# A change to a kernel

A Trainium2 kernel in Tile. Each change is traced through the code before it is run; then its result is given, and at the end why.

## The inputs

From the reference program:

~~~python
D_MODEL = 1024
BATCH = 1
SEQ = 1024
DEPTH = 1
GRID_W = 64
CTX_LEN = 256
RET_HEADS = 4
RET_DK = 128
RET_DV = 128
RET_CHUNK = 128
GLA_HEADS = 4
GLA_DK = 64
GLA_DV = 128
GLA_RANK = 16
GLA_TAU = 16.0
GLA_CHUNK = 64
RET_WIDTH = RET_HEADS * RET_DV
GLA_WIDTH = GLA_HEADS * GLA_DV
D_MIX = RET_WIDTH + GLA_WIDTH
D_FF = 2816
N_MOD = 9
ROPE_BASE = 10000.0
EPS = 1e-6
IN_WIDTHS = (RET_HEADS * RET_DK, RET_HEADS * RET_DK, RET_WIDTH, RET_WIDTH,
             GLA_HEADS * GLA_DK, GLA_HEADS * GLA_DK, GLA_WIDTH, GLA_WIDTH, GLA_RANK, GLA_RANK)
IN_COLS = sum(IN_WIDTHS)
IN_SPLITS = tuple(int(v) for v in np.cumsum(IN_WIDTHS)[:-1])
kernel_name = "hybrid_retention_gla_macaron_dit"
~~~

The reference program's inputs, by name, type and shape:

~~~text
x: float32 [1, 1024, 1024]
c: float32 [1, 1024]
ctx: float32 [1, 256, 1024]
c_ctx: float32 [1024]
ada_w: float32 [1, 1024, 9216]
ada_b: float32 [1, 9216]
norm1_w: float32 [1, 1024]
ffn1_w1: float32 [1, 1024, 2816]
ffn1_w3: float32 [1, 1024, 2816]
ffn1_w2: float32 [1, 2816, 1024]
norm2_w: float32 [1, 1024]
w_in: float32 [1, 1024, 3616]
ret_decay_f: float32 [1, 4]
ret_decay_b: float32 [1, 4]
ret_norm_w: float32 [1, 512]
gla_gate_w_f: float32 [1, 16, 256]
gla_gate_b_f: float32 [1, 256]
gla_gate_w_b: float32 [1, 16, 256]
gla_gate_b_b: float32 [1, 256]
gla_norm_w: float32 [1, 512]
w_out: float32 [1, 1024, 1024]
norm3_w: float32 [1, 1024]
ffn2_w1: float32 [1, 1024, 2816]
ffn2_w3: float32 [1, 1024, 2816]
ffn2_w2: float32 [1, 2816, 1024]
final_norm_w: float32 [1024]
~~~

## The kernel

This version passes the check below. Parts that the changes do not touch are left out, as marked.

~~~python
from contextlib import ExitStack
import numpy as np
import concourse.bass as bass
import concourse.tile as tile
from concourse import mybir
from concourse._compat import with_exitstack
F32 = mybir.dt.float32
F32R = mybir.dt.float32r
AF = mybir.ActivationFunctionType
ALU = mybir.AluOpType
PSUM = bass.MemoryType.PSUM
P = 128
D = 1024
KD = D // P
DFF = 2816
NF = DFF // P
LAT = 1024
CTX = 256
EPS = 1e-6
TGS = ((0, 512), (512, 512), (1024, 256))
ALLTG = (0, 1, 2)
LATTG = (0, 1)
class Trunk:
    def __init__(self, ctx, tc, I, out):
        self.tc, self.nc, self.I, self.out = tc, tc.nc, I, out
        self.ctx = ctx
        self.uid = 0
        self.cp = ctx.enter_context(tc.tile_pool(name="cp", bufs=1))
        self.hp = ctx.enter_context(tc.tile_pool(name="hp", bufs=1))
        self.mixd = self.nc.dram_tensor("mixd", (D, LAT), F32, kind="Internal").ap()
        self.xd = self.nc.dram_tensor("xd", (D, LAT), F32, kind="Internal").ap()
        for n, s in (("cgk", (256, CTX)), ("crk", (512, CTX)), ("cgv", (CTX, 512)), ("crv", (CTX, 512)), ("s0g", (4, P, P)),
                     ("s0r", (4, P, 2, P))):
            setattr(self, n, self.nc.dram_tensor(n, s, F32, kind="Internal").ap())
    def n(self, base):
        self.uid += 1
        return f"{base}_{self.uid}"
    def tile(self, pool, shape, dtype, tag, bufs=1):
        return pool.tile(shape, dtype, tag=tag, name=self.n(tag), bufs=bufs)
    def split(self, src, hi, lo, eng=None):
        nc = self.nc
        nc.scalar.activation(hi, src, AF.Copy)
        (eng or nc.vector).tensor_tensor(out=lo, in0=src, in1=hi.bitcast(F32), op=ALU.subtract)
    def load_w(self, src, pool=None, eng=None):
        nc = self.nc
        wc, nraw, nw = self.ring
        n = src.shape[1]
        raw = self.tile(self.wp, [P, wc], F32, "raw", nraw)[:, :n]
        hi = self.tile(pool or self.wp, [P, wc], F32R, "whi", 1 if pool else nw)[:, :n]
        lo = self.tile(pool or self.wp, [P, wc], F32R, "wlo", 1 if pool else nw)[:, :n]
        with self.tc.high_priority(offset=0 if eng else WPRI):
            nc.sync.dma_start(raw, src)
            self.split(raw, hi, lo, eng)
        return hi, lo
    def mm3(self, ps, wa, xa, start, stop):
        nc = self.nc
        nc.tensor.matmul(ps, wa[0], xa[0], start=start, stop=False)
        nc.tensor.matmul(ps, wa[0], xa[1], start=False, stop=False)
        nc.tensor.matmul(ps, wa[1], xa[0], start=False, stop=stop)
    def consts(self, cond):
        nc, I, cp = self.nc, self.I, self.cp
        self.cols = self.tile(cp, [P, I["cols"].shape[1]], F32, "cols")
        nc.sync.dma_start(self.cols, I["cols"])
        cond()
        self.ones = self.tile(cp, [P, P], F32, "ones")
        nc.vector.memset(self.ones, 1.0)
        self.mhalf = self.tile(cp, [P, 8], F32, "mhalf")
        nc.vector.memset(self.mhalf, -0.5)
        self.ident = self.tile(cp, [P, P], F32, "ident")
    def cond(self):
        self.mod = [self.tile(self.cp, [P, 72], F32, "modl"), self.tile(self.cp, [P, 40], F32, "modc")]
        self.cs = [self.cond_row("c")]
    def cond_row(self, name):
        nc = self.nc
        t = self.tile(self.dp, [P, D], F32, "cond" + name)
        for o in (0, 512):
            nc.sync.dma_start(t[:, o:o + 512], self.I[name][:, o:o + 512].broadcast_to([P, 512]))
            nc.scalar.activation(t[:, o:o + 512], t[:, o:o + 512], AF.Silu)
        return t
    def mod_col(self, j, ctxs, pool=None):
        nc = self.nc
        hs = []
        q = 512 if pool is None else D
        for o in range(0, D, q):
            t = self.tile(self.dp, [P, 512], F32, "ada", 3) if pool is None else self.tile(pool, [P, D], F32, "ada", 2)
            nc.sync.dma_start(t, self.I["adaT"][j, :, o:o + q])
            hs.append((o, t))
        w = {1: "norm1_w", 4: "norm2_w", 7: "norm3_w"}.get(j // 8)
        for s in ctxs:
            m = self.mod[s][:, j:j + 1]
            for o, t in hs:
                junk = self.tile(self.dp, [P, 512], mybir.dt.bfloat16, "junk", 1) if pool is None else t
                nc.vector.tensor_tensor_reduce(out=junk, in0=t, in1=self.cs[s][:, o:o + q], scale=1.0,
                                               scalar=m if o else self.col("ada_b")[:, j:j + 1],
                                               op0=ALU.mult, op1=ALU.add, accum_out=m)
            if w:
                nc.vector.tensor_scalar(out=m, in0=m, scalar1=1.0, scalar2=self.col(w)[:, j % 8:j % 8 + 1],
                                        op0=ALU.add, op1=ALU.mult)
            elif j // 8 in (2, 8):
                nc.vector.tensor_scalar(out=m, in0=m, scalar1=0.5, scalar2=None, op0=ALU.mult)
    def mcol(self, m, s=0):
        return self.mod[s][:, 8 * m:8 * m + 8]
    def col(self, name):
        o, n = COLS[name]
        return self.cols[:, o:o + n]
    def scr(self, pool, tag, bufs=2):
        if self.small:
            return self.tile(pool, [P, CTX], F32, {"nacc": "ghi2", "nrb": "ghi2"}.get(tag, "glo2"), 2)
        return self.tile(pool, [P, 512], F32, tag, bufs)
    def rstd(self, xk, n, pool, eng=None, one=False):
        nc = self.nc
        nb = n // P
        acc = self.scr(pool, "nacc", 1)
        for k in range(KD):
            if k == 0:
                nc.scalar.activation(acc[:, :n], xk[k], AF.Square)
            else:
                sq = self.scr(pool, "nsq")
                nc.scalar.activation(sq[:, :n], xk[k], AF.Square)
                (eng or nc.vector).tensor_tensor(out=acc[:, :n], in0=acc[:, :n], in1=sq[:, :n], op=ALU.add)
        ps = self.psN()
        for b in range(nb):
            nc.tensor.matmul(ps[:, b:b + 1], acc[:, b * P:(b + 1) * P], self.ones[:, 0:1], start=True, stop=True)
        r = self.tile(pool, [P, 8], F32, "nr", 2)
        nc.vector.tensor_scalar(out=r[:, :nb], in0=ps[:, :nb], scalar1=1.0 / D, scalar2=EPS, op0=ALU.mult, op1=ALU.add)
        nc.gpsimd.tensor_tensor(out=r[:, :nb], in0=r[:, :nb], in1=self.mhalf[:, :nb], op=ALU.pow)
        pr = ps if one else self.psN()
        for b in range(nb):
            dg = self.tile(pool, [P, P], F32, "ndiag", 1 if self.small else 2)
            nc.vector.tensor_scalar(out=dg, in0=self.ident, scalar1=r[:, b:b + 1], scalar2=None, op0=ALU.mult)
            nc.tensor.matmul(pr[:, b * P:(b + 1) * P], self.ones, dg, start=True, stop=True)
        rb = self.scr(pool, "nrb")
        nc.scalar.copy(rb[:, :n], pr[:, :n])
        return rb[:, :n]
    def norm_k(self, tg, k, a, b, rb, pool):
        nc = self.nc
        n = TGS[tg][1]
        t = self.scr(pool, "nt")[:, :n]
        hi, lo = self.h[tg][k]
        nc.vector.scalar_tensor_tensor(out=t, in0=self.x[tg][k], scalar=a[:, k:k + 1], in1=rb, op0=ALU.mult, op1=ALU.mult)
        nc.scalar.activation(hi, t, AF.Identity, bias=b[:, k:k + 1])
        nc.vector.scalar_tensor_tensor(out=lo, in0=t, scalar=b[:, k:k + 1], in1=hi.bitcast(F32), op0=ALU.add,
                                       op1=ALU.subtract)
    def norm_mod(self, tg, a, b, pool):
        rb = self.rstd(self.x[tg], TGS[tg][1], pool)
        for k in range(KD):
            self.norm_k(tg, k, a, b, rb, pool)
    def alloc_h(self, tgs, pool):
        for tg in tgs:
            n = TGS[tg][1]
            self.h[tg] = [(self.tile(pool, [P, n], F32R, f"hh{tg}{k}"), self.tile(pool, [P, n], F32R, f"hl{tg}{k}"))
                          for k in range(KD)]
    def ffn(self, w1, w3, w2, gates, tgs, last, pool, ws, first, between=None, done=None, after=None, prep=None, tick=None):
        nc, I = self.nc, self.I
        g = {}
        def s1(ps, tg):
            n = TGS[tg][1]
            s = self.tile(pool, [P, 512], F32, "silu", 3)
            nc.scalar.activation(s[:, :n], ps[:, :n], AF.Silu)
            return s
        def s3(ps, s, f, tg):
            n = TGS[tg][1]
            nc.vector.tensor_tensor(out=s[:, :n], in0=s[:, :n], in1=ps[:, :n], op=ALU.mult)
            hi = self.tile(pool, [P, n], F32R, f"ghi{tg}", 2)
            lo = self.tile(pool, [P, n], F32R, f"glo{tg}", 2)
            self.split(s[:, :n], hi, lo)
            g[f, tg] = (hi, lo)
        def Y(fs, order, after=None):
            w = [self.load_w(I[w2][f]) for f in fs]
            for tg, o, n in order:
                for m in range(KD):
                    ps = self.psB()
                    for i, f in enumerate(fs):
                        self.mm3(ps[:, :n], [t[:, m * P:(m + 1) * P] for t in w[i]], [t[:, o:o + n] for t in g[f, tg]],
                                 i == 0, i == len(fs) - 1)
                    x = self.x[tg][m][:, o:o + n]
                    nc.vector.scalar_tensor_tensor(out=x, in0=ps[:, :n], scalar=gates[int(tg == 2)][:, m:m + 1],
# ... lines 178 to 182 left out
        def H(w, tg):
            ps = self.psB() if tg == 2 else self.psA()
            self.proj(w, tg, ps)
            return ps
        def pair(f, tgs):
            w = self.load_w(I[w1][f])
            ss = {tg: s1(H(w, tg), tg) for tg in tgs}
            w = self.load_w(I[w3][f])
            for tg in tgs:
                s3(H(w, tg), ss[tg], f, tg)
        rng = lambda tgs: [(tg, 0, TGS[tg][1]) for tg in tgs]
        def first_k(pss, ids, tg, k):
            for i in ids:
                self.mm3(pss[i], self.wslice(ws[i], k), self.h[tg][k], k == 0, k == KD - 1)
        for tg in first:
            pss = [self.psB() if tg else self.psA() for _ in range(4)]
# ... lines 199 to 211 left out
        for f in range(2, NF, 2):
            w = self.load_w(I[w1][f])
            ss = {tg: s1(H(w, tg), tg) for tg in cur}
            if f > 2 and prev:
                Y(prev, rng(cur))
            w = self.load_w(I[w3][f])
            for tg in cur:
                s3(H(w, tg), ss[tg], f, tg)
            if between:
                between(f)
            if f == 2:
                Y(prev, rng(cur))
# ... lines 224 to 236 left out
    def first_w(self, w1, w3, pool, eng=None):
        I = self.I
        return [self.load_w(I[n][f], pool if (n, f) == (w3, 1) else None, eng) for f in range(2) for n in (w1, w3)]
    def load_x(self, pools, tgs, ks=tuple(range(KD))):
        nc, I = self.nc, self.I
        for tg in tgs:
            o, n = TGS[tg]
            self.x.setdefault(tg, [])
            for k in ks:
                t = self.tile(pools[tg], [P, n], F32, f"x{tg}{k}")
                src = I["xT"][k * P:(k + 1) * P, o:o + n] if tg < 2 else I["ctxT"][k * P:(k + 1) * P, :]
                nc.sync.dma_start(t, src)
                self.x[tg].append(t)
    def pe_order(self):
        return self.tc.manual_schedule(engines={mybir.EngineType.PE})
    def lg_setup(self):
        nc, I, cp = self.nc, self.I, self.cp2
        x = self.tile(cp, [P, 8], F32, "lgx")
        nc.sync.dma_start(x, I["decay"].broadcast_to([P, 8]))
        e = self.tile(cp, [P, 8], F32, "lge")
        nc.vector.memset(e, float(np.e))
        u = self.tile(cp, [P, 8], F32, "lgu")
        nc.vector.tensor_scalar(out=u, in0=x, scalar1=-1.0, scalar2=None, op0=ALU.mult)
        nc.vector.tensor_tensor(out=u, in0=u, in1=x, op=ALU.min)
        nc.gpsimd.tensor_tensor(out=u, in0=e, in1=u, op=ALU.pow)
        t = self.tile(cp, [P, 8], F32, "lgt")
        nc.vector.tensor_scalar(out=t, in0=u, scalar1=2.0, scalar2=None, op0=ALU.add)
# ... lines 264 to 270 left out
        nc.vector.tensor_tensor(out=e, in0=e, in1=u, op=ALU.mult)
        nc.vector.tensor_scalar(out=x, in0=x, scalar1=0.0, scalar2=None, op0=ALU.min)
        nc.vector.scalar_tensor_tensor(out=x, in0=e, scalar=-2.0, in1=x, op0=ALU.mult, op1=ALU.add)
        self.lg = x
        self.kd = {}
        for i, (nm, s, pos) in enumerate((("f", 0, 2), ("f0", 0, 3), ("b", 4, 0), ("b1", 4, 1))):
            t = self.tile(cp, [P, 4], F32, "kd" + nm)
# ... lines 278 to 281 left out
        self.cdec = self.tile(cp, [P, 8], F32, "cdec")
        nc.scalar.activation(self.cdec, x, AF.Exp, scale=float(P))
    def mix_setup(self):
        nc, I, cp = self.nc, self.I, self.cp2
        self.tab = self.tile(cp, [P, POSC + 4], F32, "tab")
        nc.sync.dma_start(self.tab, I["tab"])
        self.lg_setup()
        self.wg = self.tile(cp, [64, 4 * P], F32, "wg")
# ... lines 290 to 294 left out
        self.p89Tc = self.tile(cp, [32, CTX], F32, "p89Tc")
        self.p89T = {}
    def masks(self, pool):
        nc = self.nc
        self.msk = {}
        for i, h in enumerate((2, 4, 8, 16)):
            t = self.tile(pool, [P, P], F32, "mskf", 1)
            nc.sync.dma_start(t, self.I["lvlmask"][i])
            m = self.tile(pool, [P, P], mybir.dt.uint8, f"msk{h}")
# ... lines 304 to 306 left out
        for h in (1, 2, 4, 8, 16):
            self.zq[h] = [self.tile(pool, [P, 512], F32, f"z{n}{h}") for n in "qk"]
            for t in self.zq[h]:
                nc.gpsimd.memset(t, 0.0)
    def wslice(self, w, k):
        return [t[:, k * P:(k + 1) * P] for t in w]
    def proj(self, w, tg, ps, ks=tuple(range(KD))):
        n = TGS[tg][1]
        for k in ks:
            self.mm3(ps[:, :n], self.wslice(w, k), self.h[tg][k], k == ks[0], k == ks[-1])
    def load_v(self, pr, gla, tgs):
        if gla and pr == 0 and tgs == (2,):
            src, per, width = self.I["wgv0c"], 3, 288
        elif gla and pr == 0:
            src, per, width = self.I["wgv0"], 4, 288
        else:
            src, per, width = (self.I["wgv1"] if gla else self.I["wrv"][pr]), 4, 256
        ws = [self.load_w(src[i]) for i in range(src.shape[0])]
        return lambda k: [t[:, (k % per) * width:(k % per + 1) * width] for t in ws[k // per]], width
    def proj_v(self, pr, gla, tgs, vt, pool, dst=None):
        nc = self.nc
        wk, width = self.load_v(pr, gla, tgs)
        for tg in tgs:
# ... lines 330 to 332 left out
            for c in range(n // P):
                ps = self.psA()
                for k in range(KD):
                    hh = [t[:, c * P:(c + 1) * P] for t in self.h[tg][k]]
                    self.mm3(ps[:, :width], hh, wk(k), k == 0, k == KD - 1)
                if dst is None:
                    nc.scalar.copy(vt[:, 4 * tg + c, :], ps[:, :256])
                else:
                    t = self.tile(pool, [P, 512], F32, "silu", 3)[:, :256]
                    nc.scalar.copy(t, ps[:, :256])
                    nc.sync.dma_start(dst[c * P:(c + 1) * P, pr * 256:(pr + 1) * 256], t)
                if width > 256:
                    r = self.tile(pool, [P, 32], F32, "p89", 2)
                    nc.scalar.copy(r, ps[:, 256:288])
                    nc.tensor.transpose(pT[:32, c * P:(c + 1) * P], r, self.ident)
            if width > 256:
                if tg == 2:
                    nc.scalar.copy(self.p89Tc, pT[:32, :n])
                else:
                    if tg == 0:
                        t = self.tile(pool, [64, n], F32, "p89T", 1)
                    self.p89T[tg] = t[32 * tg:32 * tg + 32]
                    nc.scalar.copy(self.p89T[tg], pT[:32, :n])
    def psA(self):
        return self.tile(self.pp, [P, 512], F32, "psa", 4)
    def psB(self):
        return self.tile(self.pp, [P, 512], F32, "psb", 4)
    def dup(self, dst, src, u, n):
        nc = self.nc
        s = src[64 * u:64 * u + 64, :n]
        nc.sync.dma_start(dst[0:64, :n], s)
        nc.sync.dma_start(dst[64:128, :n], s)
    def gates(self, h, p89T, n, pool, step, X, wo=0):
# ... lines 366 to 370 left out
        nc.scalar.activation(a[:, :n], zp[:, :n], AF.Abs, bias=bias)
        nc.vector.tensor_scalar(out=gm[:, :n], in0=zp[:, :n], scalar1=bias, scalar2=0.0, op0=ALU.add, op1=ALU.min)
        nc.scalar.activation(a[:, :n], a[:, :n], AF.Exp, scale=-1.0)
        nc.scalar.activation(a[:, :n], a[:, :n], AF.Ln, bias=1.0)
        nc.vector.tensor_tensor(out=gm[:, :n], in0=gm[:, :n], in1=a[:, :n], op=ALU.subtract)
        for o in range(0, n, P):
            nc.vector.tensor_tensor_scan(X[:, o:o + P], self.ones, gm[:, o:o + P], X[:, o - 1:o] if o % step else 0.0,
                                         ALU.mult, ALU.add)
        return gm
    def ctx_gla(self, h, pool):
        nc = self.nc
# ... lines 382 to 387 left out
        X, E = self.t2(pool)[:, :n], self.t2(pool)[:, :n]
        gm = self.gates(h, self.p89Tc, n, pool, CTX, X)
        T = self.tile(pool, [P, 1], F32, "cT", 2)
        nc.vector.tensor_scalar(out=T, in0=X[:, n - 1:n], scalar1=1.0 / 16, scalar2=None, op0=ALU.mult)
        nc.vector.tensor_tensor(out=X[64:128], in0=X[64:128], in1=gm[64:128, :n], op=ALU.subtract)
        nc.scalar.activation(E[0:64], X[0:64], AF.Exp, bias=T[0:64], scale=-1.0 / 16)
        nc.scalar.activation(E[64:128], X[64:128], AF.Exp, scale=1.0 / 16)
        nc.vector.tensor_tensor(out=E, in0=E, in1=kd, op=ALU.mult)
        pt = self.psB()
# ... lines 397 to 427 left out
    def ctx_k(self, pool):
        nc, I = self.nc, self.I
        def feat(src, dst):
            w = self.load_w(src)
            ps = self.psB()
            self.proj(w, 2, ps)
            t = self.tile(pool, [P, 512], F32, "silu", 3)
            nc.scalar.copy(t[:, :CTX], ps[:, :CTX])
            nc.sync.dma_start(dst, t[:, :CTX])
# ... lines 437 to 440 left out
    def ctx_v(self, pool):
        for pr in range(2):
            self.proj_v(pr, True, (2,), None, pool, self.cgv)
        for pr in range(2):
            self.proj_v(pr, False, (2,), None, pool, self.crv)
    def t2(self, pool):
        return self.tile(pool, [P, 512], F32, "t2", NT2)
    def gate_proj(self, wsrc, pool):
        nc = self.nc
        w = self.load_w(wsrc)
        out = []
        for tg in LATTG:
            ps = self.psA()
            self.proj(w, tg, ps)
            t = self.tile(pool, [P, 512], F32, "sg", 4)
            nc.scalar.activation(t, ps, AF.Silu)
            out.append(t)
        return out
    def finish(self, on, tg, wcol, sg, hb, pool):
        nc = self.nc
# ... lines 461 to 463 left out
        if sg is None:
            t = self.tile(pool, [P, 512], F32, "qk", 8)
            nc.scalar.activation(t, pt, AF.Copy, scale=wcol)
            self.late[hb, tg] = t
        else:
            mx = self.t2(pool)
            nc.vector.scalar_tensor_tensor(out=mx, in0=pt, scalar=wcol, in1=sg[tg], op0=ALU.mult, op1=ALU.mult)
            nc.sync.dma_start(self.mixd[hb * P:(hb + 1) * P, tg * 512:(tg + 1) * 512], mx)
    def pow_half(self, r, ss, scale):
        nc = self.nc
        n = r.shape[1]
        nc.vector.tensor_scalar(out=r, in0=ss, scalar1=scale, scalar2=EPS, op0=ALU.mult, op1=ALU.add)
        nc.gpsimd.tensor_tensor(out=r, in0=r, in1=self.mhalf[:, :n], op=ALU.pow)
    def gla_proj_pair(self, pr, pool):
        nc, I = self.nc, self.I
        vt = self.tile(pool, [P, 8, 256], F32, "vt", 2)
        self.proj_v(pr, True, LATTG, vt, pool)
        qk = []
        for nm in ("wgq", "wgk"):
            w = self.load_w(I[nm][pr])
            for tg in LATTG:
                ps = self.psA()
                self.proj(w, tg, ps)
                t = self.tile(pool, [P, 512], F32, "qk", 8)
                nc.scalar.activation(t, ps, AF.Copy, scale=0.125 if nm == "wgq" else 1.0)
                qk.append(t)
        return vt, qk[:2], qk[2:]
    def ret_proj(self, h, pool):
        nc, I = self.nc, self.I
        out = {}
        ws = [self.load_w(I[nm][h]) for nm in ("wrq", "wrk")]
        for tg in LATTG:
            rope = self.tile(pool, [P, 2, 512], F32, "rope", 1)
            nc.sync.dma_start(rope, I["rope"][:, :, tg * 512:(tg + 1) * 512])
            for i in range(2):
                ps = self.psA()
                self.proj(ws[i], tg, ps)
                raw = self.tile(pool, [P, 512], F32, "rq", 1)
                nc.scalar.activation(raw, ps, AF.Copy, scale=1.0 if i else float(P) ** -0.5)
                sw = self.tile(pool, [P, 512], F32, "rs", 1)
                for a in range(4):
                    nc.sync.dma_start(sw[32 * a:32 * a + 32], raw[32 * (a ^ 1):32 * (a ^ 1) + 32])
                t = self.tile(pool, [P, 512], F32, "qk", 8)
# ... lines 507 to 509 left out
                out[i, tg] = t
        return [out[0, tg] for tg in LATTG], [out[1, tg] for tg in LATTG]
    def gla_gates(self, h, tg, pool):
        nc = self.nc
        L = self.tile(pool, [P, 512], F32, "L", 2)
# ... lines 515 to 519 left out
        g = self.t2(pool)
        nc.vector.tensor_scalar(out=g, in0=zp, scalar1=bias, scalar2=0.0, op0=ALU.add, op1=ALU.min)
        nc.scalar.activation(a, a, AF.Exp, scale=-1.0)
        nc.scalar.activation(a, a, AF.Ln, bias=1.0)
        nc.vector.tensor_tensor(out=g, in0=g, in1=a, op=ALU.subtract)
        src, o, n = g, 0, 256
        while n >= 4:
            v = src.rearrange("p (n t) -> p n t", t=2)
            nc.gpsimd.tensor_tensor(out=L[:, o:o + n], in0=v[:, :, 0], in1=v[:, :, 1], op=ALU.add)
            src, o, n = L[:, o:o + n], o + n, n // 2
        nc.scalar.activation(g, g, AF.Exp, scale=1.0 / 16)
        nc.scalar.activation(L[:, :508], L[:, :508], AF.Exp, scale=1.0 / 16)
        return g, L
    def gla_mix(self, h, vt, qp, kp, sg, pool):
        nc = self.nc
# ... lines 535 to 539 left out
        for tg in LATTG:
            A[tg], B[tg] = self.tile(pool, [P, 512], F32, f"A{tg}"), self.tile(pool, [P, 512], F32, f"B{tg}")
# ... lines 542 to 544 left out
        for hs in (1, 2, 4, 8, 16, 32, 64):
            blk = lambda t: t.rearrange("p (n t) -> p n t", t=2 * hs)
            lo, hi = slice(0, hs), slice(hs, 2 * hs)
            for tg in LATTG:
                a, bb = A[tg], B[tg]
                if hs <= 16:
                    ql, kl = self.zq[hs]
                    if hs == 1:
                        nc.scalar.activation(blk(ql)[f, :, lo], blk(a)[f, :, lo], AF.Copy, scale=2.0)
                        nc.scalar.activation(blk(ql)[b, :, hi], blk(bb)[b, :, hi], AF.Copy, scale=2.0)
                        nc.vector.tensor_tensor(out=a[f], in0=a[f], in1=g[tg][f], op=ALU.mult)
                        nc.gpsimd.tensor_tensor(out=bb[b], in0=bb[b], in1=g[tg][b], op=ALU.mult)
                    nc.vector.tensor_copy(blk(ql)[f, :, hi], blk(a)[f, :, hi])
                    nc.scalar.copy(blk(ql)[b, :, lo], blk(bb)[b, :, lo])
# ... lines 559 to 561 left out
                    for c in range(4):
                        s = slice(c * P, (c + 1) * P)
                        nc.tensor.matmul(ps[:, s], kl[:, s], ql[:, s], start=True, stop=True)
                    if hs == 16:
                        big[tg] = ps
                    elif hs == 1:
                        sc[tg] = self.tile(pool, [P, 512], F32, "sc", 2)
                        nc.scalar.copy(sc[tg], ps)
                    else:
                        nc.vector.copy_predicated(c3(sc[tg]), self.msk[hs].unsqueeze(1).to_broadcast([P, 4, P]), c3(ps))
                else:
                    for o in range(0, 512, 2 * hs):
                        r = o % P
                        l, m, e = slice(o, o + hs), slice(o + hs, o + 2 * hs), o + 2 * hs
                        nc.tensor.matmul(big[tg][r:r + hs, m], bb[f, l], a[f, m], start=True, stop=True)
                        nc.tensor.matmul(big[tg][r + hs:r + 2 * hs, l], a[b, m], bb[b, l], start=True, stop=True)
                if hs == 1:
                    e = g[tg]
                else:
                    o = 512 - 1024 // hs
                    e = L[tg][:, o:o + 512 // hs]
                e = e.rearrange("p (n t) -> p n t", t=2)
                bc = lambda i: e[:, :, i:i + 1].to_broadcast([P, 256 // hs, hs])
                nc.vector.tensor_tensor(out=blk(a)[:, :, hi], in0=blk(a)[:, :, hi], in1=bc(0), op=ALU.mult)
                nc.gpsimd.tensor_tensor(out=blk(bb)[:, :, lo], in0=blk(bb)[:, :, lo], in1=bc(1), op=ALU.mult)
        S = self.tile(pool, [P, 16, P], F32, "S", 1)
        nc.sync.dma_start(S[f, 0, :], self.s0g[h, f, :])
        nc.sync.dma_start(S[b, 7, :], self.s0g[h, b, :])
        psU = []
        for tg in LATTG:
# ... lines 592 to 602 left out
            for c in range(4):
                nc.tensor.matmul(pu[:, c * P:(c + 1) * P], kt[:, c * P:(c + 1) * P],
                                 vt[:, 4 * tg + c, u * P:(u + 1) * P], start=True, stop=True)
            psU.append(pu)
        U = lambda sl, c: psU[c // 4][sl, (c % 4) * P:(c % 4 + 1) * P]
        eT = lambda sl, c: L[c // 4][sl, 504 + c % 4:505 + c % 4]
# ... lines 609 to 612 left out
        for tg in LATTG:
# ... lines 614 to 621 left out
            ss = self.tile(pool, [P, 4], F32, "ss", 2)
            nc.vector.tensor_reduce(out=ss, in_=c3(sq), axis=mybir.AxisListType.X, op=ALU.add)
            r = self.tile(pool, [P, 4], F32, "rr", 2)
            self.pow_half(r, ss, 1.0 / P)
            on = self.t2(pool)
            for c in range(4):
                s = slice(c * P, (c + 1) * P)
                nc.scalar.activation(on[:, s], po[:, s], AF.Copy, scale=r[:, c:c + 1])
            self.finish(on, tg, self.col("gla_norm_w")[:, h:h + 1], sg, 4 + h, pool)
    def ret_mix(self, h, vt, q, k, sg, pool):
# ... lines 632 to 634 left out
        dec = self.tile(pool, [P, 4, P], F32, "dec", 1)
        lf, lb = self.lg[:, h:h + 1], self.lg[:, 4 + h:5 + h]
        for i, l in ((0, lf), (1, lb), (2, lf), (3, lb)):
            nc.scalar.activation(dec[:, i, :], tab(i), AF.Exp, scale=l)
        nc.vector.tensor_tensor(out=dec[:, 0, :], in0=dec[:, 0, :], in1=tab(4), op=ALU.mult)
        nc.vector.tensor_tensor(out=dec[:, 1, :], in0=dec[:, 1, :], in1=tab(5), op=ALU.mult)
        nc.vector.tensor_tensor(out=dec[:, 0, :], in0=dec[:, 0, :], in1=dec[:, 1, :], op=ALU.add)
        S = self.tile(pool, [P, 16, P], F32, "S", 1).rearrange("p (d c) e -> p d c e", d=2)
# ... lines 643 to 645 left out
        for tg in LATTG:
# ... lines 647 to 650 left out
            nc.scalar.copy(t, pt)
            kt.append(t)
        for d, tg in ((0, 0), (1, 1), (0, 1), (1, 0)):
            vd = self.t2(pool)
# ... lines 655 to 668 left out
        for tg in LATTG:
# ... lines 670 to 677 left out
            for d in range(2):
                t = self.t2(pool)
                nc.vector.tensor_tensor(out=c3(t), in0=c3(q[tg]), in1=dec[:, 2 + d:3 + d, :].to_broadcast([P, 4, P]),
                                        op=ALU.mult)
                qf.append(t)
            po = self.psB()
            with self.pe_order():
# ... lines 685 to 689 left out
            st = self.tile(pool, [P, 4, 6], F32, "bst", 2)
            mv = self.tile(pool, [P, 4, 2], F32, "bmv", 2)
# ... lines 692 to 695 left out
            r = self.tile(pool, [P, 4], F32, "rr", 2)
# ... lines 697 to 703 left out
    def lat_phase(self, pool):
        nc, I = self.nc, self.I
# ... lines 706 to 708 left out
        def gla_in(pr):
            gp[pr] = self.gla_proj_pair(pr, pool)
        def gla(h):
            sg = self.gate_proj(I["wgg"][h], pool)
            self.gla_mix(h, *gp[h // 2], sg, pool)
        def ret_in(pr):
            rv[pr] = self.tile(pool, [P, 8, 256], F32, "vt", 2)
            self.proj_v(pr, False, LATTG, rv[pr], pool)
        def ret(h, gate=True):
            q, k = self.ret_proj(h, pool)
            sg = self.gate_proj(I["wrg"][h], pool) if gate else None
            self.ret_mix(h, rv[h // 2], q, k, sg, pool)
        gla_in(0)
        for h in range(4):
            self.ctx_gla(h, pool)
        for h in range(4):
            self.ctx_ret(h, pool)
        gla(0)
        ret_in(0)
        ret(0)
        gla(1)
        ret(1)
        gla_in(1)
        gla(2)
        gla(3)
        ret_in(1)
        ret(2, False)
        ret(3, False)
        self.late_sg = {h: self.gate_proj(I["wrg"][h], pool) for h in (2, 3)}
    def dump(self, tiles):
        for tg in LATTG:
            o, n = TGS[tg]
            for k in range(KD):
                self.nc.sync.dma_start(self.out[k * P:(k + 1) * P, o:o + n], tiles[tg][k])
    def mixed_in(self, pool):
        nc = self.nc
        for tg in LATTG:
            for k in KORD:
                if (k, tg) in self.late:
                    raw = self.late[k, tg]
                    nc.vector.tensor_tensor(out=raw, in0=raw, in1=self.late_sg[k][tg], op=ALU.mult)
                else:
                    raw = self.tile(self.wp, [P, self.ring[0]], F32, "raw", self.ring[1])[:, :512]
                    nc.sync.dma_start(raw, self.mixd[k * P:(k + 1) * P, tg * 512:(tg + 1) * 512])
                self.split(raw, *self.h[tg][k])
    def mixed_out(self, gcol, after):
        nc, I = self.nc, self.I
        for tg in LATTG:
            for m in range(KD):
                w = self.load_w(I["wo"][m])
                ps = self.psA()
                self.proj(w, tg, ps, KORD)
                x = self.x[tg][m]
                nc.vector.scalar_tensor_tensor(out=x, in0=ps, scalar=gcol[:, m:m + 1], in1=x, op0=ALU.mult, op1=ALU.add)
            after(tg)
    def final(self, tg, o, n, pool):
        nc = self.nc
        xs = [t[:, o:o + n] for t in self.x[tg]]
        rb = self.rstd(xs, n, pool)
        c = tg * 512 + o
        for k in range(KD):
            t = self.tile(pool, [P, 512], F32, "no", 8)
            nc.vector.scalar_tensor_tensor(out=t[:, :n], in0=xs[k], scalar=self.col("final_norm_w")[:, k:k + 1],
                                           in1=rb, op0=ALU.mult, op1=ALU.mult)
            nc.sync.dma_start(self.out[k * P:(k + 1) * P, c:c + n], t[:, :n])
    def run(self, stop=None):
        nc, tc = self.nc, self.tc
        S = {}
        def opn(name, side="left"):
            S[name] = tc.tile_pool(name=name, bufs=1, reuse_waits="tile", side=side)
            return S[name].__enter__()
        def cls(name):
            S[name].__exit__(None, None, None)
        self.small = False
        self.pp = self.ctx.enter_context(self.tc.tile_pool(name="pp", bufs=1, space=PSUM, reuse_waits="tile"))
        self.wp, self.ring = opn("wp"), (D, 3, 3)
        xp = opn("xp", "right")
        self.dp = opn("dp", "right")
        self.consts(lambda: self.cond())
        self.x, self.h = {}, {}
        f1w = opn("f1w")
        I = self.I
        f1 = opn("f1")
        n1 = opn("n1")
        self.psN = self.psB
        for k in range(2):
            self.mod_col(8 + k, (0,))
            self.mod_col(k, (0,), n1)
        self.load_x((xp, xp, None), (0,))
        nc.sync.dma_start(self.ident, self.I["ident"])
        self.alloc_h((0, 1), self.hp)
        ws = []
        rb = {}
        def prep(tg, k):
            if k < 0:
                if tg == 0:
                    rb[0] = self.rstd(self.x[0], 512, n1)
                return
            if tg == 0 and k > 1:
                self.mod_col(8 + k, (0,), n1)
                self.mod_col(k, (0,), n1)
            self.norm_k(tg, k, self.mcol(1), self.mcol(0), rb[tg], n1)
            if tg == 0 and k < 3:
                for n, f in ((("w11", 0), ("w13", 0)), (("w11", 1),), (("w13", 1),))[k]:
                    ws.append(self.load_w(I[n][f], f1w if (n, f) == ("w13", 1) else None, nc.gpsimd))
            if tg == 0 and 2 <= k < 6:
                self.load_x((xp, xp, None), (1,), (2 * k - 4, 2 * k - 3))
            if tg == 0 and k == 5:
                rb[1] = self.rstd(self.x[1], 512, n1)
            if tg == 0 and k == KD - 1:
                self.cs.append(self.cond_row("c_ctx"))
        todo = [(8 * m + k, (0,)) for m in (2,) for k in range(KD)]
        todo += [(8 * m + k, (1,)) for k in range(KD) for m in (1, 0)]
        todo += [(16 + k, (1,)) for k in range(KD)]
        todo += [(8 * m + k, (0, 1) if m < 5 else (0,)) for m in (4, 3, 5, 7, 6, 8) for k in range(KD)]
        todo.reverse()
        def between(f):
            for _ in range(min(BETW.get(f, BETW[0]), len(todo))):
                with tc.high_priority(offset=-LOWPRI):
                    self.mod_col(*todo.pop())
            if f == CTXF:
                cls("n1")
                self.hc = opn("hc")
                self.load_x((None, None, self.hc), (2,))
                self.alloc_h((2,), self.hc)
                self.small = True
                self.psN = self.psB
                self.norm_mod(2, self.mcol(1, 1), self.mcol(0, 1), f1)
                self.psN = self.psA
                self.small = False
        count = [0]
        def tick():
            count[0] += 1
            if len(todo) <= TTHR and todo and count[0] % TICK == 0:
                with tc.high_priority(offset=-LOWPRI2):
                    self.mod_col(*todo.pop())
        def done():
            cls("dp")
            self.n2 = opn("n2", "right")
        def after(tg, o, n):
            s = int(tg == 2)
            self.alloc_h((tg,), self.hc if s else self.hp)
            if tg == 1:
                self.ctx_k(f1)
            self.norm_mod(tg, self.mcol(4, s), self.mcol(3, s), self.n2)
            for k in range(KD if not s else 0):
                c = TGS[tg][0]
                nc.sync.dma_start(self.xd[k * P:(k + 1) * P, c:c + n], self.x[tg][k])
        last = [(2, 0, 256), (0, 0, 512), (1, 0, 512)]
        self.ffn("w11", "w13", "w12", [self.mcol(2, 0), self.mcol(2, 1)], ALLTG, last, f1, ws, LATTG, between, done,
                 after, prep, tick)
        cls("n2"), cls("xp")
        self.cp2 = opn("cp2", "right")
        self.mix_setup()
        self.ctx_v(f1)
        cls("hc"), cls("f1"), cls("f1w"), cls("wp")
        self.wp, self.ring = opn("wp"), (1152, 2, 2)
        mx = opn("mx")
        self.lat_phase(mx)
        self.alloc_h((0, 1), self.hp)
        self.mixed_in(mx)
        cls("mx"), cls("wp"), cls("cp2")
        self.wp, self.ring = opn("wp"), (D, 3, 3)
        xp = opn("xp")
        self.x = {}
        for tg in LATTG:
            o, n = TGS[tg]
            self.x[tg] = [self.tile(xp, [P, n], F32, f"x{tg}{k}") for k in range(KD)]
            for k in range(KD):
                nc.sync.dma_start(self.x[tg][k], self.xd[k * P:(k + 1) * P, o:o + n])
        n3 = opn("n3")
        self.psN = self.psB
        self.mixed_out(self.mcol(5), lambda tg: (self.alloc_h((tg,), self.hp),
                                                 self.norm_mod(tg, self.mcol(7), self.mcol(6), n3)))
        f2w = opn("f2w")
        ws = self.first_w("w21", "w23", f2w)
        f2 = opn("f2")
        self.psN = self.psA
        last = [(0, 0, 512), (1, 0, 256), (1, 256, 256)]
        self.ffn("w21", "w23", "w22", [self.mcol(8)], LATTG, last, f2, ws, LATTG,
                 after=lambda tg, o, n: self.final(tg, o, n, n3))
        cls("f2"), cls("f2w"), cls("n3"), cls("xp"), cls("wp")
NT2 = 5
POSC = 6 * P
WPRI = 200
LOWPRI = 600
CTXF = 2
BETW = {2: 32, 0: 6}
TICK = 3
LOWPRI2 = 0
TTHR = 0
KORD = (0, 4, 1, 5, 6, 7, 2, 3)
COLS = {}
_o = 0
for _n, _w in (("ada_b", 72), ("norm1_w", 8), ("norm2_w", 8), ("norm3_w", 8), ("final_norm_w", 8),
               ("ret_norm_w", 4), ("gla_norm_w", 4), ("gla_b", 4)):
    COLS[_n] = (_o, _w)
    _o += _w
@with_exitstack
def trunk(ctx, tc, I, out, stop=None):
    Trunk(ctx, tc, I, out).run(stop)
def layout(inputs):
    g = {k: np.ascontiguousarray(v) for k, v in inputs.items()}
    c = np.ascontiguousarray
    A = {}
    A["xT"] = c(g["x"][0].T)
    A["ctxT"] = c(g["ctx"][0].T)
    A["c"] = c(g["c"].reshape(1, D))
    A["c_ctx"] = c(g["c_ctx"].reshape(1, D))
    A["adaT"] = c(g["ada_w"][0].T).reshape(72, P, D)
    def cols(v):
        return v.reshape(-1, P).T
    bf, bb = (g[f"gla_gate_b_{d}"][0].reshape(4, 64) for d in "fb")
    g["gla_b"] = np.concatenate([bf, bb], axis=1)
    A["cols"] = c(np.concatenate([cols(g[n].reshape(-1)) for n in COLS], axis=1))
    for i in (1, 2):
        for j in (1, 3):
            w = g[f"ffn{i}_w{j}"][0].reshape(KD, P, NF, P).transpose(2, 1, 0, 3)
            A[f"w{i}{j}"] = c(w).reshape(NF, P, D)
        A[f"w{i}2"] = g[f"ffn{i}_w2"][0].reshape(NF, P, D)
    w = g["w_in"][0]
    parts = np.split(w, np.cumsum([512] * 4 + [256] * 2 + [512] * 2), axis=1)
    def chunks(m):
        return c(m.reshape(KD, P, -1, P).transpose(2, 1, 0, 3)).reshape(-1, P, D)
    for nm, i in (("wrq", 0), ("wrk", 1), ("wrg", 3), ("wgq", 4), ("wgk", 5), ("wgg", 7)):
        A[nm] = chunks(parts[i])
    def vpack(m, per):
        kk = -(-KD // per)
        m = m.reshape(KD, P, m.shape[1])
        m = np.concatenate([m, np.zeros((kk * per - KD,) + m.shape[1:], m.dtype)], axis=0)
        m = m.reshape(kk, per, P, -1).transpose(0, 2, 1, 3).reshape(kk, P, -1)
        return c(m)
    A["wrv"] = np.stack([vpack(parts[2][:, i * 256:(i + 1) * 256], 4) for i in range(2)])
    A["wgv0"] = vpack(np.concatenate([parts[6][:, :256], parts[8]], axis=1), 4)
    A["wgv0c"] = vpack(np.concatenate([parts[6][:, :256], parts[8]], axis=1), 3)
    A["wgv1"] = vpack(parts[6][:, 256:], 4)
    A["wo"] = chunks(g["w_out"][0])
    A["wgf"], A["wgb"] = g["gla_gate_w_f"][0], g["gla_gate_w_b"][0]
    A["decay"] = c(np.concatenate([g["ret_decay_f"][0], g["ret_decay_b"][0]])).reshape(1, 8)
    j, i = np.arange(P)[:, None], np.arange(P)[None, :]
    full = np.ones((P, 1))
    A["tab"] = c(np.concatenate([np.maximum(i - j, 0), np.maximum(j - i, 0), full * (i + 1), full * (P - i),
                                 i >= j, j >= i, j, j + P, P - 1 - j, 2 * P - 1 - j], axis=1).astype(np.float32))
    lv = [(i // (2 * h) == j // (2 * h)) & (i // h != j // h) for h in (2, 4, 8)] + [i // 16 != j // 16]
    A["lvlmask"] = c(np.stack(lv).astype(np.float32))
    tok = np.arange(LAT)
    d = np.arange(P)
    fr = (10000.0 ** (-np.arange(32) / 32)).astype(np.float32)[d % 32]
    pos = np.where(d[:, None] < 64, tok[None, :] // 64, tok[None, :] % 64).astype(np.float32)
    ang = (pos * fr[:, None]).astype(np.float64)
    sgn = np.where(d % 64 < 32, -1.0, 1.0)[:, None]
    A["rope"] = c(np.stack([np.cos(ang), np.sin(ang) * sgn], axis=1).astype(np.float32))
    A["ident"] = np.eye(P, dtype=np.float32)
    return A
def kernel(**inputs):
    import concourse.bacc as bacc
    from concourse.bass_utils import run_bass_kernel_spmd
    nc = bacc.Bacc("TRN2", target_bir_lowering=False, num_devices=1)
    arrays = layout(inputs)
    I = {k: nc.dram_tensor(f"in_{k}", v.shape, F32, kind="ExternalInput").ap() for k, v in arrays.items()}
    out = nc.dram_tensor("out_xT", (D, LAT), F32, kind="ExternalOutput").ap()
    with tile.TileContext(nc) as tc:
        trunk(tc, I, out)
    r = run_bass_kernel_spmd(nc, [{f"in_{k}": v for k, v in arrays.items()}], core_ids=[0])
    return np.ascontiguousarray(r.results[0]["out_xT"].T).reshape(1, LAT, D)
~~~

## The check

Each version is built for the chip and then run in the instruction-level simulator with its race detector on. The run must end, and the outputs must be finite and agree with the reference within bounds. A version can fail by a data race, a semaphore race, a deadlock, NaN or inf, wrong values, a read of memory that it has not written, or a refusal by the build. The simulator fills memory that was never written with NaN and refuses most reads of bytes that still belong to an earlier tile. Tile gives a tile its slot at its first write; tiles of one tag take their slots in the order in which the code first writes them, while other ready work may be reordered; a deadlock over slots is found when the kernel is built.

## Change 1, to the kernel above

~~~diff
--- before.py
+++ after.py
@@ -893,10 +893,10 @@
 WPRI = 200
 LOWPRI = 600
 CTXF = 2
-BETW = {2: 32, 0: 6}
-TICK = 3
+BETW = {2: 24, 0: 0}
+TICK = 1
 LOWPRI2 = 0
-TTHR = 0
+TTHR = 48
 KORD = (0, 4, 1, 5, 6, 7, 2, 3)
 COLS = {}
 _o = 0
~~~

### Trace

1. The diff has one hunk of host constants.
 - `BETW` goes from `{2: 32, 0: 6}` to `{2: 24, 0: 0}`. It sets how many `mod_col` calls `between` issues per trip, which touches `dp` tags "ada" and "junk" and columns of `modl`/`modc`.
 - `TICK` goes from 3 to 1, the spacing of pops in `tick`.
 - `TTHR` goes from 0 to 48, the list length at or below which `tick` may pop.
 - No shape, PSUM bank or pool is changed.

2. Length of `todo` in `run`:
 - `(8 * m + k, (0,)) for m in (2,)` gives 8.
 - `for k in range(KD) for m in (1, 0)` with `(1,)` gives 16.
 - `(16 + k, (1,))` gives 8.
 - `m in (4, 3, 5, 7, 6, 8)` gives 48.

 The total is 80. `todo.reverse()` followed by `pop()` serves them in that order.

3. Old trips: `between(2)` popped 32, leaving 48. Each later trip popped `min(6, len)`, so f=4, 6, ..., 18 (eight trips) emptied the list before f=20. `tick` with the old `TTHR` needed `len(todo) <= 0 and todo`, which is never true, so it did nothing.

4. New first trip, f=2: `min(BETW.get(2, ...), 80)` is 24. The pops are eight for m=2 latent and sixteen for m=1 and m=0 of context, leaving 56. Does the `CTXF` block in the same call lack an operand? It runs `self.norm_mod(2, self.mcol(1, 1), self.mcol(0, 1), f1)`, which reads `modc` columns 8:16 and 0:8. Those are exactly the sixteen just traced, so that read is covered.

5. Middle trip, f=10, and last trip, f=20: `BETW.get(f, BETW[0])` is 0, so `range(0)` pops nothing. Length stays 56.

6. Does `tick` take over? Its condition is `if len(todo) <= TTHR and todo and count[0] % TICK == 0`. With `TTHR` 48 and length 56 the first term is `56 <= 48`, false on every call, however often the call comes. The length can fall only by a pop, and both pops are now blocked: one by the zero count, the other by the threshold. Before the f=2 trip the length is 80, also above 48. The list therefore sticks at 56.

7. Can unseen lines of `ffn` drain it? `todo` is local to `run`, which is printed whole. `prep`, `done` and `after` do not pop from it. An unseen call of `between` with any f other than 2 pops 0; a second call with f=2 would also repeat `cls("n1")` and the context load, so it cannot be the ordinary route. Where the unseen lines call `tick` is left out, but the count of calls does not matter.

8. Which columns remain unwritten? These are `modc` 16:24 (m=2 of context), `modc` 24:40 (m=3, 4) and `modl` 24:72 (m=3 to 8). The only writer of a `mod` column is `mod_col`, through `accum_out=m` and the following `tensor_scalar` on the same column. No memset covers `modl` or `modc`, and they sit in `cp`, opened first with one slot each.

9. Who reads them? `ffn` gets `[self.mcol(2, 0), self.mcol(2, 1)]`, and `Y` uses `scalar=gates[int(tg == 2)][:, m:m + 1]` in a VectorE instruction writing `x`. For tg 2 that is `modc` 16:24; `last` names `(2, 0, 256)`. The Trainium skill's Vector engine page says a [P, 1] scalar operand is read per partition, so all 128 unwritten values enter. `after` then runs `norm_mod(tg, self.mcol(4, s), self.mcol(3, s), ...)`, whose latent columns also lack a writer, so the latent output is hit as well as the context.

10. Could another fault come earlier? The issued `mod_col` calls use the same tags and the same three "ada" slots, with fewer users before `cls("dp")`; nothing new waits on them. A missing writer leaves no wait that could stick, since the reader simply has no producer to depend on. Context `cs[1]` is appended in `prep` at k=7, and the sixteen context columns use it as before.

11. Weighing: the sticking at 56 is fixed arithmetic on every schedule. The unwritten bytes are in tiles otherwise written in part, in the first pool, so they hold the simulator's NaN fill rather than an earlier tile's data. The gate read puts NaN into the context residual, and latent modulation follows. The likeliest first report is NaN on the way; a report worded as an unwritten read is the close alternative.

Verdict before the run: it produces NaN or inf (chance of passing: 3 in 100).

### Result

The version read memory that it had not written, or went out of bounds.

~~~text
RuntimeError: Attempt to read data for sbuf tensor modc_3_76 (id: 8) accessed memory that's uninitialized
~~~

## Trying a fix

Steps 6 and 8 found this: `modc_3_76` is the "modc" tile; the message gives no column. The repair tried here brings `todo` to `TTHR`, 48. Popping 32 in `between(2)` does so and writes context gates 16:24 before that trip's `Y`; raising `TTHR` would leave them to `tick`.

~~~diff
--- before.py
+++ after.py
@@ -894,5 +894,5 @@
 LOWPRI = 600
 CTXF = 2
-BETW = {2: 24, 0: 0}
+BETW = {2: 32, 0: 0}
 TICK = 1
 LOWPRI2 = 0
~~~

After `between(2)` the list holds 80 - 32 = 48, so `48 <= 48` lets `tick` pop at every call, and all columns of m=2 are already traced. Later trips still pop nothing in `between`, as the change wants. The remaining risk is the number and place of the `tick` calls, which stand on left-out lines: 48 are needed before `done` closes `dp`. Ten trips likely give more than that. Chance of passing: 88 in 100.

The patched version passed the check.

The run confirms that with 48 entries left `tick` drains the list soon enough for every column that is read; it does not show where its calls stand, which the forecast guessed from left-out lines. The patch cures the fault, not run on a chip. It gives up the 24: eight context gate columns return to `between`. `done` still closes `dp` without emptying `todo`; a drain there, before the close, would remove the dependence on the number of `tick` calls (not run).

## Why change 1 failed

The deciding rule, from the check, is that a version can fail by a read of memory that it has not written. Before the change, 32 pops at f=2 and 6 on each of eight later trips emptied the list whatever `tick` did. A chip would be harmed too: by the code no instruction produces these modulation columns, so whatever SBUF held would enter the residual through the gates and the modulation (not run).

The trace in hindsight. The cause was right, but the kind of failure named first was not: the run reported an uninitialized read, not NaN. Step 6 decided it; steps 2 to 5 recount correctly. Step 11 is false in "The likeliest first report is NaN on the way", and in that the gate read "puts NaN into the context residual": the simulator refused the read of `modc`, so the run ended before any NaN was reported. The first result settles that some part of `modc` was unwritten when it was read; which column it does not say. That the writer is missing rather than late comes from the count in steps 4 to 6, and the pass of the patched version, with eight more pops at f=2, agrees with it. Step 9 quoted the `Y` operand from a printed line, but the lines that choose the groups there are partly left out.

To carry over. When a change retunes counts and thresholds that drain a work list, run the list length through every trip and check that each entry is popped before the first read of what it writes; if an entry that is read never gets popped, the first report to expect is the read of the unwritten tile.
